# A change to a kernel

A Trainium2 kernel in raw Bass for eight cores. Each change is traced through the code before it is run; then its result is given, and at the end why.

## The inputs

From the reference program:

~~~python
D_MODEL = 2048
BATCH = 16
SEQ = 256
DEPTH = 1
DEC_BATCH = 4
DEC_SEQ = 2048
PAST_LEN = 256
GRID_W = 64
ATT_HEAD_DIM = 64
V_HEAD_DIM = 2 * ATT_HEAD_DIM
ATT_WIDTH = D_MODEL // 2
N_ATT_HEADS = ATT_WIDTH // V_HEAD_DIM
QK_WIDTH = N_ATT_HEADS * 2 * ATT_HEAD_DIM
SGU_WIDTH = D_MODEL // 2
SGU_GROUP_DIM = 128
N_SGU_GROUPS = SGU_WIDTH // SGU_GROUP_DIM
CHUNK = 128
MIX_WIDTH = ATT_WIDTH + SGU_WIDTH
IN_WIDTH = 2 * QK_WIDTH + ATT_WIDTH + 2 * SGU_WIDTH
D_FF = 4 * D_MODEL
Q_BLOCK = 128
ROPE_BASE = 10000.0
EPS = 1e-6
kernel_name = "hybrid_diffattn_sgu_dit_step"
def setup_inputs(seed: int = 0) -> dict:
    key = jax.random.key(seed)
    ks = jax.random.split(key, 24)
    f32 = jnp.float32
    nrm = lambda k, s, sc: jax.random.normal(k, s, f32) * sc
    L, D = DEPTH, D_MODEL
    return {
        "x_prompt": nrm(ks[0], (BATCH, SEQ, D), 1.0),
        "x_sample": nrm(ks[1], (DEC_BATCH, DEC_SEQ, D), 1.0),
        "cache_k": nrm(ks[2], (DEC_BATCH, L, PAST_LEN, N_ATT_HEADS, 2, ATT_HEAD_DIM), 1.0),
        "cache_v": nrm(ks[3], (DEC_BATCH, L, PAST_LEN, N_ATT_HEADS, V_HEAD_DIM), 1.0),
        "c": nrm(ks[4], (DEC_BATCH, D), 1.0),
        "c_ctx": nrm(ks[5], (D,), 1.0),
        "w_ada": nrm(ks[6], (L, D, 6 * D), 0.5 * D ** -0.5),
        "b_ada": nrm(ks[7], (L, 6 * D), 0.02),
        "norm1_w": 1.0 + nrm(ks[8], (L, D), 0.02),
        "norm2_w": 1.0 + nrm(ks[9], (L, D), 0.02),
        "w_in": nrm(ks[10], (L, D, IN_WIDTH), D ** -0.5),
        "q_norm_w": 1.0 + nrm(ks[11], (L, ATT_HEAD_DIM), 0.02),
        "k_norm_w": 1.0 + nrm(ks[12], (L, ATT_HEAD_DIM), 0.02),
        "lambda_q1": nrm(ks[13], (L, ATT_HEAD_DIM), 0.1),
        "lambda_k1": nrm(ks[14], (L, ATT_HEAD_DIM), 0.1),
        "lambda_q2": nrm(ks[15], (L, ATT_HEAD_DIM), 0.1),
        "lambda_k2": nrm(ks[16], (L, ATT_HEAD_DIM), 0.1),
        "subln_w": 1.0 + nrm(ks[17], (L, V_HEAD_DIM), 0.02),
        "sgu_norm_w": 1.0 + nrm(ks[18], (L, SGU_WIDTH), 0.02),
        "w_s": nrm(ks[19], (L, N_SGU_GROUPS, CHUNK, CHUNK), CHUNK ** -0.5),
        "b_s": 1.0 + nrm(ks[20], (L, N_SGU_GROUPS, CHUNK), 0.01),
        "w_o": nrm(ks[21], (L, MIX_WIDTH, D), MIX_WIDTH ** -0.5),
        "w_ff1": nrm(ks[22], (L, D, D_FF), D ** -0.5),
        "w_ff2": nrm(ks[23], (L, D_FF, D), D_FF ** -0.5),
    }
~~~

## The kernel

This version passes the check below. Parts that the changes do not touch are left out, as marked.

~~~python
import heapq
import math
from collections import deque
import numpy as np
import concourse.bass as bass
import concourse.mybir as mybir
from concourse.bass_utils import run_bass_kernel_spmd
F32 = mybir.dt.float32
BF16 = mybir.dt.bfloat16
AF = mybir.ActivationFunctionType
ALU = mybir.AluOpType
AX = mybir.AxisListType
D = 2048
NCORES = 8
EPS = 1e-6
LAM_INIT = 0.8 - 0.6 * math.exp(-0.3 * 0)
NTOK = 1536
K = 1024
SB = 16512
SBEND = 229344
NGRAN = 57400
ENGS = ("pe", "act", "dve", "pool", "sp")
LN_SET = "natural_log_exp_and_others"
GELU_SET = "gelu_apprx_tanh_and_others"
PE_SWITCH = 100.0
DMA_RATE = 315.0
ADA_SLACK = 2000.0
DMA_LAT = 1900.0
LAT = {"pe": 330.0, "act": 200.0, "dve": 150.0, "pool": 200.0}
class Node:
    __slots__ = ("eng", "dma", "sem", "val", "snap")
class Ev:
    __slots__ = ("done", "cbs")
    def __init__(self):
        self.done = False
        self.cbs = []
    def then(self, f):
        if self.done:
            f()
        else:
            self.cbs.append(f)
    def fire(self):
        self.done = True
        cbs, self.cbs = self.cbs, []
        for f in cbs:
            f()
class Pool:
    def __init__(self, S, items=()):
        self.S = S
        self.free = deque(items)
        self.want = []
        self.held = set()
    def give(self, x):
        for r in self.want:
            if r[0] == "fix" and x in r[2]:
                r[2].discard(x)
                if not r[2]:
                    self.want.remove(r)
                    self.S.wake(r[3], None)
                return
        self.free.append(x)
        self.serve()
    def serve(self):
        while self.free:
            best = None
            for r in self.want:
                if r[0] == "any" and (best is None or r[1] < best[1]):
                    best = r
            if best is None:
                return
            self.want.remove(best)
            self.S.wake(best[3], self.free.popleft())
    def ask(self, th):
        self.S.seq += 1
        self.want.append(("any", (th.prio, self.S.seq), None, th))
        self.serve()
    def ask_fixed(self, th, items):
        missing = set(items)
        for x in items:
            if x in self.free:
                self.free.remove(x)
                missing.discard(x)
        if not missing:
            self.S.wake(th, None)
        else:
            self.want.append(("fix", 0, missing, th))
class Thread:
    __slots__ = ("gen", "prio", "end")
class Sched:
    def __init__(self, nc):
        self.nc = nc
        self.eng = {"pe": nc.tensor, "act": nc.scalar, "dve": nc.vector, "pool": nc.gpsimd, "sp": nc.sync}
        self.esem = {e: nc.alloc_semaphore("c_" + e) for e in ENGS}
# ... lines 94 to 119 left out
    def sbuf(self, name, shape, dt, off):
        h = self.nc.alloc_sbuf_tensor_at(name, list(shape), dt, offset=off)
        a = h[:]
        size = 2 if dt == BF16 else 4
        row = int(np.prod(shape[1:]))
        assert off % 32 == 0 and off + row * size <= SBEND, (name, off)
        self.tens[a.tensor.name] = ("s", off, row, size)
        return a
    def psum(self, name):
        a = self.nc.alloc_psum_tensor(name, [128, 4096], F32)[:]
        self.tens[a.tensor.name] = ("p", 4096)
        return a
    def banks_of(self, ap):
        size = 2 if ap.dtype == BF16 else 4
        row = 16384 // size
        lo = ap.offset % row
        hi = lo + sum(st * (n - 1) for st, n in ap.ap[1:])
        return range(lo * size // 2048, hi * size // 2048 + 1)
# ... lines 138 to 160 left out
    def add(self, eng, fn, reads=(), writes=(), key=None, dr=(), dw=()):
# ... lines 162 to 228 left out
        E = self.eng[eng]
# ... lines 230 to 241 left out
        if dma:
            name = "d_" + key
            if name not in self.sems:
                self.sems[name] = self.nc.alloc_semaphore(name)
# ... lines 246 to 273 left out
        return nd
    def at(self, dt, f):
        self.seq += 1
        heapq.heappush(self.heap, (self.now + dt, self.seq, f))
    def post(self, eng, cost, emit, lat, mode=None, nbytes=0, prio=None):
        ev = Ev()
        self.seq += 1
        heapq.heappush(self.q[eng], (self.prio if prio is None else prio, self.seq, ev, cost, emit, lat, mode, nbytes))
        self.backlog[eng] += cost
        self.at(0, lambda: self.dispatch(eng))
        return ev
# ... lines 285 to 295 left out
        def end():
            self.busy[eng] = False
            if nbytes:
                self.transfer(eng, nbytes, ev)
            else:
                self.at(lat, ev.fire)
            self.dispatch(eng)
        self.at(cost, end)
    def transfer(self, ring, nbytes, ev):
        self.dma_advance()
        self.rings[ring].append([float(nbytes), ev, float(nbytes)])
        self.dma_plan()
    def shares(self):
        act = [k for k, r in self.rings.items() if r]
        tot = sum(self.rings[k][0][2] for k in act)
        return {k: DMA_RATE * self.rings[k][0][2] / tot for k in act}
    def dma_advance(self):
        for k, v in self.shares().items():
            self.rings[k][0][0] -= (self.now - self.dma_t) * v
        self.dma_t = self.now
# ... lines 316 to 322 left out
        def tick():
            if ver != self.dma_ver:
                return
            self.dma_advance()
            for r in self.rings.values():
                if r and r[0][0] <= 1.0:
                    self.at(DMA_LAT, r.popleft()[1].fire)
            self.dma_plan()
        self.at(max(left, 0.0), tick)
    def wake(self, th, val):
        self.at(0, lambda: self.step(th, val))
    def spawn(self, gen, prio):
        th = Thread()
        th.gen, th.prio, th.end = gen, prio, Ev()
        self.live += 1
        self.wake(th, None)
        return th.end
    def step(self, th, val):
        while True:
# ... lines 342 to 368 left out
            n = [len(left)]
            def one():
                n[0] -= 1
                if n[0] == 0:
                    self.wake(th, None)
# ... lines 374 to 376 left out
    def run(self):
        while self.heap:
            t, _, f = heapq.heappop(self.heap)
            self.now = t
            f()
        assert self.live == 0, "threads that wait for ever: %d" % self.live
    def pick(self, costs):
        return min(costs, key=lambda e: max(self.until[e], self.now) + self.backlog[e] + costs[e])
    def is_ps(self, ap):
        return self.tens[ap.tensor.name][0] == "p"
    def mm(self, ops, mode="full", cost=None, prio=None):
        def fn(e):
            for o, l, r, st, sp in ops:
                ins = e.matmul(o, lhsT=l, rhs=r, start=st, stop=sp, skip_group_check=True)
            return ins
        if cost is None:
            cost = sum(count(o[2]) / 2.4 + 2.5 for o in ops) * 1.01
        return self.post("pe", cost, lambda: self.add("pe", fn, reads=[x for o in ops for x in (o[1], o[2])],
                                                      writes=[o[0] for o in ops]), LAT["pe"], mode=mode, prio=prio)
    def tr(self, ops, ident):
        def fn(e):
            for o, i in ops:
                ins = e.transpose(o, i, ident)
            return ins
        return self.post("pe", 57.0 * len(ops), lambda: self.add("pe", fn, reads=[o[1] for o in ops] + [ident],
                                                                 writes=[o[0] for o in ops]), LAT["pe"], mode="full")
    def cact(self, n, aps=0, accum=False):
        return (170 if n > 64 else 205) + 0.833 * n + 93 * aps + (190 if accum else 0)
    def cdve(self, aps, n, two=False, scal=0, accum=False):
        b16 = all(a.dtype == BF16 for a in aps)
        ps = any(self.is_ps(a) for a in aps)
        if two:
            f = 2 if b16 else 1
        elif ps:
            f = 2 if b16 else 1
        else:
            f = 2 if scal or not b16 else 4
        return (140 + n / f + (120 if ps and scal else 0)) / 0.96 + (85 if accum else 0)
    def act(self, out, in_, func, bias=0.0, scale=1.0, accum=None):
        rd = [in_] + [x for x in (bias, scale) if not isinstance(x, float)]
        kw = {} if accum is None else {"accum_out": accum}
        return self.post("act", self.cact(count(in_), len(rd) - 1, accum is not None), lambda: self.add(
            "act", lambda e: e.activation(out=out, in_=in_, func=func, bias=bias, scale=scale, **kw),
            reads=rd, writes=[out] + ([accum] if accum is not None else [])), LAT["act"])
    def acts(self, ops, cost, table=()):
        def emit():
            if table:
                self.nc.scalar.preload_act_table_set(table[0])
            for out, in_, func, bias, scale in ops:
                rd = [in_] + [x for x in (bias, scale) if not isinstance(x, float)]
                self.add("act", lambda e: e.activation(out=out, in_=in_, func=func, bias=bias, scale=scale), reads=rd, writes=[out])
            if table:
                self.nc.scalar.preload_act_table_set(table[1])
        return self.post("act", cost, emit, LAT["act"])
    def table(self, name):
        return self.post("act", 1300.0, lambda: self.nc.scalar.preload_act_table_set(name), 0.0)
    def tt(self, out, a, b, op, eng="dve"):
        if eng == "any":
            eng = self.pick({"dve": self.cdve((out, a, b), count(a), two=True), "pool": 150 + 2.5 * count(a)})
        cost = self.cdve((out, a, b), count(a), two=True) if eng == "dve" else 150 + 2.5 * count(a)
        return self.post(eng, cost, lambda: self.add(eng, lambda e: e.tensor_tensor(out=out, in0=a, in1=b, op=op),
                                                     reads=[a, b], writes=[out]), LAT[eng])
    def ts(self, out, a, s1, s2, op0, op1=ALU.bypass):
        rd = [a] + [x for x in (s1, s2) if x is not None and not isinstance(x, float)]
        kw = {} if s2 is None else {"op1": op1}
        return self.post("dve", self.cdve((out, a), count(a), scal=len(rd) - 1), lambda: self.add(
            "dve", lambda e: e.tensor_scalar(out=out, in0=a, scalar1=s1, scalar2=s2, op0=op0, **kw), reads=rd, writes=[out]), LAT["dve"])
    def affine(self, out, a, scale, bias):
# ... lines 445 to 456 left out
        return self.ts(out, a, scale, bias, ALU.mult, ALU.add)
    def stt(self, out, a, s, b, op0, op1, accum=None):
        rd = [a, b] + ([s] if not isinstance(s, float) else [])
        kw = {} if accum is None else {"accum_out": accum}
        return self.post("dve", (140 + count(a)) / 0.96 + (85 if accum is not None else 0), lambda: self.add(
            "dve", lambda e: e.scalar_tensor_tensor(out=out, in0=a, scalar=s, in1=b, op0=op0, op1=op1, **kw),
            reads=rd, writes=[out] + ([accum] if accum is not None else [])), LAT["dve"])
    def copy(self, out, a, eng="any"):
        if eng == "any":
            eng = self.pick({"act": self.cact(count(a)), "dve": self.cdve((out, a), count(a))})
        if eng == "act":
            return self.act(out, a, AF.Copy)
        return self.post("dve", self.cdve((out, a), count(a)), lambda: self.add(
            "dve", lambda e: e.tensor_copy(out=out, in_=a), reads=[a], writes=[out]), LAT["dve"])
    def red(self, out, a):
        return self.post("dve", (140 + count(a)) / 0.96, lambda: self.add(
            "dve", lambda e: e.tensor_reduce(out=out, in_=a, axis=AX.X, op=ALU.add), reads=[a], writes=[out]), LAT["dve"])
    def recip(self, out, a):
        return self.post("dve", 200.0, lambda: self.add("dve", lambda e: e.reciprocal(out=out, in_=a), reads=[a], writes=[out]), LAT["dve"])
    def memset(self, a, v):
        return self.post("dve", (70 + count(a)) / 0.96, lambda: self.add("dve", lambda e: e.memset(a, v), writes=[a]), LAT["dve"])
    def load(self, out, src, key, cast=False, dr=(), prio=None, parts=1):
        if parts > 1:
            n = out.shape[1] // parts
            left = [parts]
            ev = Ev()
            def one():
                left[0] -= 1
                if not left[0]:
                    ev.fire()
            for i in range(parts):
                self.load(out[:, i * n:(i + 1) * n], src[:, i * n:(i + 1) * n], "%s_%d" % (key, i), cast, dr, prio).then(one)
            return ev
        eng = "pool" if cast else "sp"
        nb = 128 * count(src) * 4 if src.ap[0][1] == 128 else 4 * int(np.prod([n for _, n in src.ap]))
        return self.post(eng, 600.0 if cast else 450.0, lambda: self.add(
            eng, lambda e: e.dma_start(out=out, in_=src), writes=[out], key=key, dr=dr), 0, nbytes=nb, prio=prio)
    def store(self, dst, in_, key, dw=(), prio=None, rows=128):
        nb = rows * count(in_) * (2 if in_.dtype == BF16 else 4)
        return self.post("sp", 450.0, lambda: self.add(
            "sp", lambda e: e.dma_start(out=dst, in_=in_), reads=[in_], key=key, dw=dw), 0, nbytes=nb, prio=prio)
    def turn(self, out, in_, key, sbuf_src=True, dr=(), prio=None):
        n = count(out)
        return self.post("sp", 300.0 + 1.7 * n, lambda: self.add(
            "sp", lambda e: e.dma_start_transpose(out=out, in_=in_), reads=[in_] if sbuf_src else [], writes=[out], key=key, dr=dr),
            0, nbytes=n * 256 * 2, prio=prio)
    def wait_all_stores(self, keys):
        for k in keys:
            nd = self.nodes[self.dlast[k]]
            if self.known["sp"].get(nd.sem, 0) < nd.val:
                self.nc.sync.wait_ge(self.sems[nd.sem], nd.val)
def count(ap):
    return int(np.prod([n for _, n in ap.ap[1:]]))
def bview(ap, dims):
    return bass.AP(ap.tensor, ap.offset, [list(ap.ap[0])] + [list(d) for d in dims])
def flat(ap):
    n = len(ap.shape)
    if n == 2:
        return ap
    names = "abcd"[:n - 1]
    return ap.rearrange("p %s -> p (%s)" % (" ".join(names), " ".join(names)))
def build_program():
    nc = bass.Bass("TRN2", target_bir_lowering=False)
    def din(name, shape):
        return nc.dram_tensor(name, list(shape), F32, kind="ExternalInput").ap()
    def dout(name, shape):
        return nc.dram_tensor(name, list(shape), F32, kind="ExternalOutput").ap()
    xp = din("xp", [512, D]); xs = din("xs", [2048, D])
    ck = din("ck", [256, 1024]); cv = din("cv", [256, 1024])
    cT = din("cT", [128, 16, 2])
    wa0 = din("wa0", [8, 128, 8192]); wa1 = din("wa1", [32, 128, 4096])
    bcol = din("bcol", [128, 4, 16, 2]); brow = din("brow", [16, 16, 32])
    nwc = din("nwc", [128, 2, 16, 2])
    wqkv = din("wqkv", [12, 128, 4096])
    wg = din("wg", [4, 128, 4096]); wu = din("wu", [8, 128, 2048]); wo = din("wo", [4, 128, 8192])
    wf1 = din("wf1", [32, 128, 4096]); wf2 = din("wf2", [32, 128, 4096])
    qkw = din("qkw", [128, 4, 64]); lamv = din("lamv", [128, 4, 64])
    sublnw = din("sublnw", [128, 128]); sgunw = din("sgunw", [128, 8])
    wsT = din("wsT", [128, 1024]); bsb = din("bsb", [128, 1024])
    ident = din("ident", [128, 128]); selsum = din("selsum", [128, 2])
    rcos = din("rcos", [128, 16, 64]); rsin = din("rsin", [128, 16, 64])
    yp = dout("yp", [512, D]); ys = dout("ys", [1024, D]); sk = dout("sk", [512, 1024]); sv = dout("sv", [512, 1024])
    gsc = nc.dram_tensor("gsc", [2, 2, D], F32).ap()
    gpart = nc.dram_tensor("gpart", [2, 8, 4, 2, 256], F32).ap()
    attd = nc.dram_tensor("attd", [12, 128, 8, 128], BF16).ap()
    x1d = nc.dram_tensor("x1d", [12, 128, D], F32).ap()
    def xrows(tt):
        return xp[tt * 128:(tt + 1) * 128, :] if tt < 4 else xs[(tt - 4) * 128:(tt - 3) * 128, :]
    def yrows(tt):
        return yp[tt * 128:(tt + 1) * 128, :] if tt < 4 else ys[(tt - 4) * 128:(tt - 3) * 128, :]
    S = Sched(nc)
    PS = S.psum("ps")
    PSB = PS.bitcast(BF16)
    banks = Pool(S, range(8))
    def bank(j):
        return PS[:, j * 512:(j + 1) * 512]
    def bank16(j):
        return PSB[:, j * 1024:(j + 1) * 1024]
    o = [0]
    def const(name, shape, dt=F32):
        size = int(np.prod(shape[1:])) * (2 if dt == BF16 else 4)
        a = S.sbuf(name, shape, dt, SB + o[0])
        o[0] += (size + 31) // 32 * 32
        return a
# ... lines 561 to 566 left out
    qkw_t = const("qkw_t", [128, 4, 64])
# ... lines 568 to 573 left out
    assert o[0] <= 6 * K, o[0]
    cosq = S.sbuf("cosq", [128, 8, 64], BF16, SB + 6 * K); sinq = S.sbuf("sinq", [128, 8, 64], BF16, SB + 7 * K)
    cosk = S.sbuf("cosk", [128, 16, 64], BF16, SB + 8 * K); sink = S.sbuf("sink", [128, 16, 64], BF16, SB + 10 * K)
    hT = S.sbuf("hT", [128, 16, NTOK], BF16, SB + 14 * K)
    h2T = hT
    hO = S.sbuf("hO", [128, 16, 1024], BF16, SB + 62 * K)
    def hts(kc, tt, n=1):
        if tt < 12:
            return hT[:, kc, tt * 128:(tt + n) * 128]
        return hO[:, kc, (tt - 12) * 128:(tt - 12 + n) * 128]
    wring = [S.sbuf("wr%d" % i, [128, 16, 256], BF16, SB + (94 + 8 * i) * K) for i in range(3)]
    SLOT = 28864
    b0 = SB + 118 * K
    KT, QT, VV = [], [], []
    for i in range(2):
        b = b0 + i * SLOT
        KT.append(S.sbuf("KT%d" % i, [128, 22, 2, 128], BF16, b))
        QT.append(S.sbuf("QT%d" % i, [128, 12, 2, 128], BF16, b + 11264))
        VV.append(S.sbuf("VV%d" % i, [128, 22, 2, 130], BF16, b + 11264 + 6144))
    slot1 = b0 + SLOT
    z1 = b0 + 2 * SLOT
    p1 = z1 + 16 * K
    sqs = Pool(S, [S.sbuf("sq%d" % i, [128, 512], F32, z1 + i * 2048) for i in range(2)])
    t1s = Pool(S, [S.sbuf("t1", [128, 512], F32, z1 + 4096)])
    t2s = Pool(S, [S.sbuf("t2", [128, 512], F32, z1 + 6144)])
    kr = [S.sbuf("kr%d" % i, [128, 512], BF16, z1 + 8192 + i * 1024) for i in range(8)]
    krs = Pool(S, range(8))
    Pt = [S.sbuf("P%d" % i, [128, 2, 1024], BF16, p1 + i * 4096) for i in range(3)]
    Ps = Pool(S)
    modl = S.sbuf("modl", [128, 256], F32, p1 + 12 * K)
    ots = Pool(S, [S.sbuf("ot%d" % i, [128, 256], F32, p1 + (13 + i) * K) for i in range(2)])
    on = [S.sbuf("on%d" % i, [128, 256], BF16, p1 + 15 * K + i * 512) for i in range(4)]
    ons = Pool(S, range(4))
    ada = [S.sbuf("ada%d" % i, [128, 16, 512], BF16, b) for i, b in enumerate((SB + 62 * K, SB + 78 * K, b0))]
    adas = Pool(S, range(3))
    xt = [S.sbuf("xt%d" % i, [128, D], F32, b) for i, b in enumerate((p1, p1 + 8 * K, slot1))]
    xts = Pool(S, range(3))
    xn = [S.sbuf("xn%d" % i, [128, D], BF16, slot1 + (8 + 4 * i) * K) for i in range(5)]
    xns = Pool(S, range(5))
    mod0 = S.sbuf("mod0", [128, 512], F32, z1)
    cT_t = S.sbuf("cT_t", [128, 16, 2], F32, z1 + 2048)
    cE_t = S.sbuf("cE_t", [128, 16, 2], F32, z1 + 2048 + 128)
    lam_t = S.sbuf("lam_t", [128, 4, 64], F32, z1 + 2304)
    lam_p = S.sbuf("lam_p", [128, 2, 64], F32, z1 + 3328)
    tab_s = S.sbuf("tab_s", [128, 16, 64], F32, z1 + 4096)
    tab_c = S.sbuf("tab_c", [128, 16, 64], F32, z1 + 8192)
    def evs(n):
        return [Ev() for _ in range(n)]
    def link(op, ev):
        op.then(ev.fire)
        return op
    def rsqrt(out, in_, scale):
        return S.acts([(out, in_, AF.Ln, epsc[:, 0:1], scale), (out, out, AF.Exp, 0.0, -0.5)], 480.0)
    EARLY = 6
    PO, RP, CH, NX, EG = True, 20, 20, 18, 11
    ada_ev, xev, xnev, raw_ev = [evs(4) for _ in range(8)], evs(20), evs(20), evs(EARLY)
    mod_ev, h_ev = evs(4), evs(4)
    sc_ev, ident_ev, const_ev, tab_ev, lam_ev = Ev(), Ev(), Ev(), Ev(), Ev()
    group_ev = {}
    W0 = {k: Ev() for k in "qkv"}
    xbuf, xnbuf = {}, {}
    def loads0():
        def ada_load(u):
            j = yield adas
            adabuf[u] = j
            for i in range(4):
                c = slice(i * 2048, (i + 1) * 2048)
                link(S.load(flat(ada[j])[:, c], wa0[u][:, c], "big%d_%d" % (j, i), cast=True), ada_ev[u][i])
        def w_load(i):
            link(S.load(flat(wring[i]), wqkv[i], "wr%d" % i, cast=True, parts=4), W0["qkv"[i]])
        yield from ada_load(0)
        link(S.load(identb, ident, "ident", cast=True), ident_ev)
        yield from ada_load(1)
        w_load(0)
        yield from ada_load(2)
        w_load(1)
        for u in range(3, 8):
            yield from ada_load(u)
        adabuf_ev.fire()
        w_load(2)
    adabuf = {}
    adabuf_ev = Ev()
    def loads1():
        yield link(S.load(cT_t, cT, "cT"), Ev())
        S.memset(epsc, EPS)
        a = S.memset(scT, 0.0)
        yield S.act(cE_t, cT_t, AF.Exp, scale=-1.0)
        yield S.act(cE_t, cE_t, AF.Ln, bias=1.0)
        yield [a, S.act(cE_t, cE_t, AF.Exp, scale=-1.0)]
        yield link(S.tt(scT[:, :, 0:2], cT_t, cE_t, ALU.mult), sc_ev)
    def x_loads():
        def one(tt):
            j = yield xts
            xbuf[tt] = j
            q = tt >= EARLY
            link(S.load(xt[j], xrows(tt), "x%s%d" % ("q" if q else "", j), cast=q), xev[tt])
        for tt in range(2):
            yield from one(tt)
        yield [S.load(bcol_t, bcol, "bcol"), S.load(nw_t, nwc, "nwc"), S.load(sel_t, selsum, "sel")]
        const_ev.fire()
        for tt in range(2, EARLY):
            yield from one(tt)
        ops = [S.load(qkw_t, qkw, "qkw"), S.load(lam_t, lamv, "lamv"), S.load(subw, sublnw, "subw"), S.load(sgw, sgunw, "sgw"),
               S.load(tab_c, rcos, "rcos"), S.load(tab_s, rsin, "rsin")]
        S.spawn(tables(ops), 28)
        yield adabuf_ev
        for tt in range(EARLY, 20):
            yield from one(tt)
    def tables(ops):
        yield ops
        done = []
        for (dst, src, n, w) in ((cosq, tab_c, 8, 0), (cosk, tab_c, 16, 2), (sinq, tab_s, 8, 1), (sink, tab_s, 16, 3)):
            done.append(S.tt(dst, src[:, 0:n, :], qkw_t[:, w:w + 1, :].to_broadcast([128, n, 64]), ALU.mult))
        done.append(S.ts(subw, subw, 1.0 - LAM_INIT, None, ALU.mult))
        yield [S.tt(lam_p[:, j, :], lam_t[:, 2 * j, :], lam_t[:, 2 * j + 1, :], ALU.mult) for j in range(2)]
        st = yield stats
        yield S.red(st[:, 0:2], lam_p)
        yield S.act(st[:, 2:4], st[:, 0:2], AF.Exp)
        yield S.tt(neglam, st[:, 3:4], st[:, 2:3], ALU.subtract)
        yield S.ts(neglam, neglam, -LAM_INIT, None, ALU.add)
        stats.give(st)
        yield done
        tab_ev.fire()
    def ada_mm(W, b, n, ks=range(16)):
        return S.mm([(b[32 * (kc % 4):32 * (kc % 4) + 32, 0:n], scT[:, kc, :], W[:, kc, :], kc < 4, kc >= 12) for kc in ks],
                    mode="col", cost=0.108 * n * len(ks))
    def ada_cols(mod, b, n, ch, k0, which):
        m = n // 128
        yield S.mm([(b[:, i * 2:i * 2 + 2], mod[:, i * 128:(i + 1) * 128], sel_t, i == 0, i == m - 1) for i in range(m)],
                   mode="f32", cost=110.0 * m)
        src = b[:, 0:2 * m].rearrange("p (k r) -> p k r", r=2)
        bc = bcol_t[:, 2 * which + ch, k0:k0 + m, :]
        A, B = (A1, S1) if which == 0 else (A2, S2)
        if ch == 0:
            yield S.tt(B[:, k0:k0 + m, :], src, bc, ALU.add)
        else:
            yield S.tt(modc[:, 0:m, :], src, bc, ALU.add)
            yield S.stt(A[:, k0:k0 + m, :], modc[:, 0:m, :], 1.0, nw_t[:, which, k0:k0 + m, :], ALU.add, ALU.mult)
    def ada0():
# ... lines 713 to 725 left out
    def norm_x(tt):
        yield xev[tt]
        b = xbuf[tt]
        j = yield xns
        st = yield stats
        yield S.act(xn[j], xt[b], AF.Square, accum=st[:, 0:1])
        yield rsqrt(st[:, 1:2], st[:, 0:1], 1.0 / D)
        yield S.affine(xn[j], xt[b], st[:, 1:2], None)
        xts.give(b)
        stats.give(st)
        xnbuf[tt] = j
        xnev[tt].fire()
    def early_tile(tt):
        yield [xnev[tt], ident_ev]
        src = xn[xnbuf[tt]]
# ... lines 741 to 750 left out
    def early_mod():
        for b in range(4):
            yield [mod_ev[b]] + raw_ev
            ops = []
            for t0, n, r in ((0, 4, 0), (4, EARLY - 4, 1)):
                for kc in range(b * 4, b * 4 + 4):
                    ops.append(S.affine(hts(kc, t0, n), hts(kc, t0, n), A1[:, kc, r:r + 1], S1[:, kc, r:r + 1]))
            yield ops
            h_ev[b].fire()
    def late_group(t0, n):
# ... lines 761 to 763 left out
        def out(j, k2, op):
            yield op
            ops = []
            for kc in (2 * k2, 2 * k2 + 1):
                c = (kc % 2) * n * 128
                ops.append(S.affine(hts(kc, t0, n), bank16(j)[:, c:c + n * 128], A1[:, kc, r:r + 1], S1[:, kc, r:r + 1]))
            yield ops
            banks.give(j)
        for k2 in range(8):
            j = yield banks
            op = S.tr([(bank16(j)[:, (c * n + i) * 128:(c * n + i + 1) * 128], xn[xnbuf[t0 + i]][:, (2 * k2 + c) * 128:(2 * k2 + c + 1) * 128])
                       for c in range(2) for i in range(n)], identb)
            ends.append(S.spawn(out(j, k2, op), EG))
        yield op
        for i in range(n):
            xns.give(xnbuf[t0 + i])
        yield ends
        group_ev[t0].fire()
    KTev = [evs(11) for _ in range(4)]
    QTev = [evs(6) for _ in range(4)]
    VVev = [evs(11) for _ in range(4)]
    proj_end, att_end, sc_end, av_done = evs(4), evs(5), evs(5), evs(5)
    chains = {p: [] for p in range(4)}
    for e in (att_end, sc_end, av_done):
        e[4].fire()
    def chain_qk(b, kind, t0, p, op):
        s = p % 2
        g8 = lambda a: a.rearrange("p (g d) -> p g d", d=64)
        yield op
        z = bank(b)
        sq = yield sqs
        st = yield stats
# ... lines 796 to 807 left out
        yield rsqrt(st, st, 1.0 / 64)
        rb = bview(st, ((1, 8), (0, 64)))
        if t0 < 4:
            yield S.tt(g8(sq), g8(z), rb, ALU.mult)
            if p > 0:
                t1s.give(z)
            else:
                banks.give(b)
            stats.give(st)
            kj = yield krs
            wi = 0 if kind == "q" else 2
            ops = [S.tt(g8(kr[kj]), g8(sq), bview(qkw_t[:, wi, :], ((0, 8), (1, 64))), ALU.mult)]
            if kind == "k":
                kf = yield t2s
                for hf in range(2):
                    ops.append(S.tt(bview(kf[:, hf * 16:hf * 16 + 1], ((64, 8), (32, 2), (1, 16))),
                                    bview(sq[:, hf * 32:hf * 32 + 1], ((64, 8), (16, 2), (1, 16))),
                                    bview(qkw_t[:, wi, hf * 32:hf * 32 + 1], ((0, 8), (16, 2), (1, 16))), ALU.mult))
            yield ops
            sqs.give(sq)
            if kind == "k":
                S.store(sk[t0 * 128:(t0 + 2) * 128, p * 256:(p + 1) * 256].rearrange("(t p) n -> p t n", p=128),
                        kf.rearrange("p (t n) -> p t n", t=2), "sk").then(lambda: t2s.give(kf))
        else:
            sqs.give(sq)
            if not early:
                kj = yield krs
                yield S.tt(g8(kr[kj]), g8(z), rb, ALU.mult)
                banks.give(b)
            yield S.spawn(rope(kr[kj], kind, t0 - 4, rb if early else None), 23 if p else RP + (1 if kind == 'q' else 0))
            stats.give(st)
        dst = QT[s] if kind == "q" else KT[s]
        yield att_end[p - 2 if p >= 2 else 4]
        yield S.turn(dst[:, t0:t0 + 2].rearrange("p t h n -> p (t h) n"), kr[kj], "kr%d" % kj)
        krs.give(kj)
        (QTev if kind == "q" else KTev)[p][t0 // 2].fire()
    def rope(zn, kind, ti, rb=None):
        t1 = yield t1s
        t2 = yield t2s
        ct, sn = (cosq, sinq) if kind == "q" else (cosk, sink)
        ops = [S.tt(bview(t1, ((256, 2), (64, 4), (1, 64))), bview(zn, ((256, 2), (64, 4), (1, 64))),
                    bview(ct[:, ti, :], ((64, 2), (0, 4), (1, 64))), ALU.mult, eng="any" if PO else "dve")]
        d3 = ((256, 2), (64, 4), (1, 32))
        for hf in range(2):
            ops.append(S.tt(bview(t2[:, hf * 32:hf * 32 + 1], d3), bview(zn[:, 32 - hf * 32:33 - hf * 32], d3),
                            bview(sn[:, ti, hf * 32:hf * 32 + 1], ((64, 2), (0, 4), (1, 32))), ALU.mult))
        yield ops
        if rb is None:
            yield S.tt(zn, t1, t2, ALU.add, eng="any")
        else:
            yield S.tt(t1, t1, t2, ALU.add, eng="any")
            yield S.tt(zn.rearrange("p (g d) -> p g d", d=64), t1.rearrange("p (g d) -> p g d", d=64), rb, ALU.mult)
        t1s.give(t1)
        t2s.give(t2)
    def chain_v(b, t0, p, op):
        s = p % 2
        yield [op, att_end[p - 2 if p >= 2 else 4]]
        dst = VV[s][:, t0:t0 + 2, :, 0:128]
        v4 = lambda a: a.rearrange("p (t h d) -> p t h d", t=2, h=2)
        sv_rows = sv[t0 * 128:(t0 + 2) * 128, p * 256:(p + 1) * 256].rearrange("(t p) n -> p t n", p=128) if t0 < 4 else None
        if t0 < 4:
            vf = yield t2s
            yield S.copy(vf, bank(b))
            banks.give(b)
            yield S.copy(dst, v4(vf))
        else:
            yield S.copy(dst, v4(bank(b)))
            banks.give(b)
        VVev[p][t0 // 2].fire()
        if t0 < 4:
            S.store(sv_rows, vf.rearrange("p (t n) -> p t n", t=2), "sk").then(lambda: t2s.give(vf))
    def cached(p):
        s = p % 2
        yield att_end[p - 2 if p >= 2 else 4]
        ops = [S.memset(VV[s][:, :, :, 128:130], 1.0)]
        for t in range(2):
            ops.append(S.load(VV[s][:, 20 + t, :, 0:128], cv[t * 128:(t + 1) * 128, p * 256:(p + 1) * 256].rearrange("p (h d) -> p h d", d=128),
                              "cv%d" % t, cast=True))
        kj = yield krs
        ops.append(S.load(kr[kj].rearrange("p (t n) -> p t n", t=2), ck[:, p * 256:(p + 1) * 256].rearrange("(t p) n -> p t n", p=128),
                          "ck", cast=True))
        yield ops
        VVev[p][10].fire()
        yield S.turn(KT[s][:, 20:22].rearrange("p t h n -> p (t h) n"), kr[kj], "kr%d" % kj)
        krs.give(kj)
        KTev[p][10].fire()
    def spawn_chain(b, kind, t0, p, op):
        g = chain_v(b, t0, p, op) if kind == "v" else chain_qk(b, kind, t0, p, op)
        chains[p].append(S.spawn(g, CH if p == 0 else 22))
    def proj_bank(W, kind, t0, p):
        b = yield banks
        for i in range(2):
            for k0 in range(0, 16, 4):
                op = S.mm([(bank(b)[:, i * 256:(i + 1) * 256], hts(kc, t0 + i), W[:, kc, :], kc == 0, kc == 15) for kc in range(k0, k0 + 4)])
        spawn_chain(b, kind, t0, p, op)
        return op
    w_free = Pool(S)
    v0_end = Ev()
    def proj0():
# ... lines 907 to 921 left out
        for t0 in range(0, EARLY, 2):
            yield from proj_bank(wring[2], "v", t0, 0)
        for t0 in range(EARLY, 20, 2):
            g = max(x for x in group_ev if x <= t0)
            yield group_ev[g]
            for k, kind in enumerate("qkv"):
# ... lines 928 to 930 left out
                if kind == "q" and t0 == 10:
                    op.then(lambda: w_free.give(0))
                if kind == "k" and t0 == 18:
                    op.then(lambda: w_free.give(1))
        op.then(v0_end.fire)
        op.then(proj_end[0].fire)
    ORD = "kqv"
    wev = {}
# ... lines 939 to 942 left out
    def w_loads():
        for p, k in blocks:
            j = yield w_free
            wslot[p, k] = j
            link(S.load(flat(wring[j]), wg[k] if p == 4 else wqkv[3 * p + "qkv".index(k)], "wr%d" % j, cast=True, parts=4), wev[p, k])
    def proj(p):
        yield [proj_end[p - 1]]
        chains[p].append(S.spawn(cached(p), 21))
        for k in ORD:
            yield wev[p, k]
            j = wslot[p, k]
            for t0 in range(0, 12 if k == "q" else 20, 2):
                op = yield from proj_bank(wring[j], k, t0, p)
            op.then(lambda j=j: w_free.give(j))
        op.then(proj_end[p].fire)
    ada_end, ada_mm_end = Ev(), Ev()
    def ada1():
        def row_sums(c, u, stores):
            yield stores
            yield gtok
            b = brs[u % 2]
            yield [S.load(b, brow[:, c * 8 + u, :], "br%d" % (u % 2)), S.load(gp, bass.AP(gpart.tensor, (c * 8 + u) * 2048, [[32, 16], [512, 4], [1, 32]]), "gp", dr=[("gp", c, u, r) for r in range(2)])]
            gst = yield gsts
            yield S.red(gst, bview(gp, ((1, 32), (32, 4))))
            gtok.give(0)
            yield S.tt(gst, gst, b, ALU.add)
            yield [S.store(gsc[c, r, u * 256:(u + 1) * 256].rearrange("(b n) -> b n", n=32), gst[r * 8:r * 8 + 8, :], "gst%d" % r,
                           dw=[("gsc", c, u, r)], rows=8) for r in range(2)]
            gsts.give(gst)
        gtok = Pool(S, [0])
        ends = []
        def tiles(i0, i1, w, name, m):
            nxt = S.load(flat(w), wa1[i0], name, cast=True, parts=4)
            for i in range(i0, i1):
                chunk, u = divmod(i, 8)
                ld = nxt
                yield ld
                yield ADA_SLACK
                j = yield banks
                yield ada_mm(w, bank(j), 256)
                if i < i1 - 1:
                    nxt = S.load(flat(w), wa1[i + 1], name, cast=True, parts=4)
                yield S.copy(m, bank(j)[:, 0:256])
                if chunk < 2:
                    yield from ada_cols(m, bank(j), 256, chunk, u * 2, 1)
                    banks.give(j)
                else:
# ... lines 990 to 1005 left out
    O = [bank(4), bank(5)]
# ... lines 1007 to 1023 left out
        t0 = q0 // 128
# ... lines 1025 to 1028 left out
    def attention(p):
# ... lines 1030 to 1075 left out
        for i0 in range(0, len(items), 4):
# ... lines 1077 to 1089 left out
            left = [2]
            def one():
                left[0] -= 1
                if left[0] == 0:
                    Stok.give(0)
# ... lines 1095 to 1127 left out
    UORD = (6, 7, 0, 1, 2, 3, 4, 5)
    GORD = [(nb, t0) for nb in range(2) for t0 in (4, 6, 8, 10, 0, 2)]
# ... lines 1130 to 1134 left out
    def gate_load(i, g):
        return S.load(g, bass.AP(gsc.tensor, i * 2 * D, [[0, 128], [D, 2], [1, D]]), "g%d" % i, cast=True,
                      dr=[("gsc", i, u, r) for u in range(8) for r in range(2)])
    def gates():
        yield proj_end[3]
        def out(j, t0, nb, op):
            yield op
            r = rawa[:, t0:t0 + 2, :] if t0 < 4 else rawb[:, t0 - 4:t0 - 2, :]
            yield S.copy(r[:, :, nb * 256:(nb + 1) * 256], bank(j).rearrange("p (t n) -> p t n", t=2))
            banks.give(j)
            rawd[t0][nb].fire()
            rawd[t0 + 1][nb].fire()
        ends = []
        last = {nb: max(i for i, x in enumerate(GORD) if x[0] == nb) for nb in range(4)}
        for n, (nb, t0) in enumerate(GORD):
# ... lines 1150 to 1171 left out
        ops = [S.load(flat(bs_t), bsb, "bsb")]
        def first_gate():
            yield ada_end
            link(gate_load(0, g1_t), g1_ev)
# ... lines 1176 to 1183 left out
    def wu_go(gi, j):
        wubuf[gi] = j
        link(S.load(flat(wu_t[j]), wu[gi], "wu%d" % j, cast=True, parts=2), wu_ev[gi])
    def chains_end(p):
        ev = Ev()
        def wait():
            yield proj_end[p]
            yield chains[p]
            ev.fire()
        S.spawn(wait(), 50)
        return ev
# ... lines 1195 to 1200 left out
            def part(tt, st):
                yield rawd[tt]
                yield S.act(raw[tt], raw[tt], AF.Gelu_apprx_tanh, accum=st[:, 0:1])
                if S.pick({"act": S.cact(1024, 0, True), "dve": 1300.0}) == "act":
                    yield S.act(gn[:, tt, :], raw[tt], AF.Square, accum=st[:, 2:3])
                else:
                    yield S.stt(gn[:, tt, :], raw[tt], 1.0, raw[tt], ALU.mult, ALU.mult, accum=st[:, 2:3])
                yield S.ts(st[:, 3:4], st[:, 0:1], 1.0 / 1024, None, ALU.mult)
                yield S.tt(st[:, 4:5], st[:, 3:4], st[:, 3:4], ALU.mult)
                yield S.stt(st[:, 5:6], st[:, 2:3], 1.0 / 1024, st[:, 4:5], ALU.mult, ALU.subtract)
# ... lines 1211 to 1220 left out
            def tail(tt, st):
                yield S.ts(gn[:, tt, :], raw[tt], st[:, 3:4], st[:, 6:7], ALU.subtract, ALU.mult)
                stats.give(st)
# ... lines 1224 to 1267 left out
    def wo_loads():
        yield gn_ev
        for tt in range(12):
            j = yield atts
            atbuf[tt] = j
            yield att_ev[tt // 2]
            link(S.turn(att_t[j], attd[tt].rearrange("p h d -> p (h d)"), "at%d" % j, sbuf_src=False, dr=[("att", tt, h) for h in range(8)]), at_ev[tt])
    def xw_loads():
        yield mix_end
        for tt in range(12):
            j = yield xws
            xwbuf[tt] = j
            link(S.load(xw[j], xrows(tt), "xw%d" % j), xw_ev[tt])
    def wo_thread():
        yield u_end
        def out(j, tt, nb, op):
            r = 0 if tt < 4 else 1
            c = slice(nb * 512, (nb + 1) * 512)
            yield [op, g1_ev]
            tw = yield tms
            yield S.tt(tw, bank(j), g1_t[:, r, c], ALU.mult)
            banks.give(j)
            yield xw_ev[tt]
            b = xwbuf[tt]
            yield S.tt(xw[b][:, c], xw[b][:, c], tw, ALU.add)
            tms.give(tw)
        for tt in range(12):
# ... lines 1295 to 1322 left out
        yield S.act(xm[j], xw[b], AF.Square, accum=st[:, 0:1])
# ... lines 1324 to 1330 left out
    def mod2(tb):
        yield h2raw[tb * 4:tb * 4 + 4] + [ada_end]
        r = 0 if tb == 0 else 1
        yield [S.affine(hts(kc, tb * 4, 4), hts(kc, tb * 4, 4), A2[:, kc, r:r + 1], S2[:, kc, r:r + 1]) for kc in range(16)]
        h2_ev[tb].fire()
    def ln_again():
        yield mix_end
        yield S.table(LN_SET)
        ln_ev.fire()
# ... lines 1340 to 1351 left out
    FOLD = 3
    lent = {}
    def wf_loads():
        yield mix_end
        for k in order:
            if k[1] == 0 and k[0] == "1" and k[2] >= 2:
                yield [wo_end] + h2raw
                j = k[2]
                lent[k] = Ev()
            else:
                j = yield wfs
            wfbuf[k] = j
            link(S.load(wf_t[j], (wf1 if k[0] == "1" else wf2)[k[1] * 4 + k[2]], "wf%d" % j, cast=True), wf_ev[k])
    def ff():
        yield wo_end
        def out1(j, fc, tb, op):
            yield op
            rl = yield tms
            yield S.act(rl, bank(j), AF.Relu)
            banks.give(j)
            yield S.tt(aT[:, fc, tb * 512:(tb + 1) * 512], rl, rl, ALU.mult)
            tms.give(rl)
# ... lines 1374 to 1399 left out
        for rd in range(8):
# ... lines 1401 to 1407 left out
            for i, (j, f, tb) in enumerate(seq):
                k = ("1", rd, j)
                yield [wf_ev[k]] + ([h2_ev[tb]] if rd == 0 else [])
                W = wf_t[wfbuf[k]].rearrange("p (k n) -> p k n", k=16)
# ... lines 1412 to 1418 left out
            for nb in range(4):
                k = ("2", rd, nb)
                yield wf_ev[k]
                W = wf_t[wfbuf[k]].rearrange("p (k n) -> p k n", k=8)
# ... lines 1423 to 1436 left out
    for tt in range(20):
        S.spawn(norm_x(tt), NX)
    for tt in range(EARLY):
        S.spawn(early_tile(tt), 6)
    S.spawn(early_mod(), 5)
    for t0, n in ((6, 2), (8, 4), (12, 4), (16, 4)):
# ... lines 1443 to 1462 left out
    S.run()
    S.wait_all_stores([k for k in S.dlast if k[:3] == "acc" or k[:2] == "sk"])
    return nc
PM = np.arange(64).reshape(2, 2, 16).transpose(1, 0, 2).reshape(64)
PR = np.arange(64).reshape(2, 32)[::-1].reshape(64)
def _rope(order):
    freqs = (10000.0 ** (-np.arange(16, dtype=np.float32) / 16)).astype(np.float32)
    ar = (order // 64).astype(np.float32)[:, None] * freqs
    ac = (order % 64).astype(np.float32)[:, None] * freqs
    ang = np.concatenate([ar, ar, ac, ac], axis=-1)
    cos = np.cos(ang).astype(np.float32)
    sin = np.sin(ang).astype(np.float32)
    sgn = np.concatenate([-np.ones(16), np.ones(16), -np.ones(16), np.ones(16)]).astype(np.float32)
    lay = lambda a: np.ascontiguousarray(a[:, PM].reshape(16, 128, 64).transpose(1, 0, 2))
    return lay(cos), lay(sin * sgn)
def _pack(w, n):
    kk, nn = w.shape
    return np.ascontiguousarray(w.reshape(kk // 128, 128, nn // n, n).transpose(2, 1, 0, 3).reshape(nn // n, 128, kk // 128 * n))
_NC_CACHE = {}
def kernel(x_prompt, x_sample, cache_k, cache_v, c, c_ctx, w_ada, b_ada, norm1_w, norm2_w, w_in,
           q_norm_w, k_norm_w, lambda_q1, lambda_k1, lambda_q2, lambda_k2, subln_w, sgu_norm_w,
           w_s, b_s, w_o, w_ff1, w_ff2):
    f = lambda a: np.ascontiguousarray(np.asarray(a, dtype=np.float32))
    x_prompt, x_sample, cache_k, cache_v, c, c_ctx = map(f, (x_prompt, x_sample, cache_k, cache_v, c, c_ctx))
    rep = lambda a: np.ascontiguousarray(np.broadcast_to(a[None], (128,) + a.shape))
    colr = lambda v: np.repeat(v.reshape(16, 128).T[:, :, None], 2, axis=2)
    wa = f(w_ada)[0]
    ba = f(b_ada)[0].reshape(6, D)
    win = f(w_in)[0]
    dperm = lambda a: a.reshape(a.shape[:-1] + (16, 64))[..., PM].reshape(a.shape)
    a_sh1 = _pack(wa[:, 0:D], 512); a_sc1 = _pack(wa[:, D:2 * D], 512)
    wa0 = np.stack([x for b in range(4) for x in (a_sc1[b], a_sh1[b])])
    wa1 = np.concatenate([_pack(wa[:, ch * D:(ch + 1) * D], 256) for ch in (3, 4, 2, 5)])
    qkv = [_pack(dperm(win[:, 0:1024]), 256), _pack(dperm(win[:, 1024:2048]), 256), _pack(win[:, 2048:3072], 256)]
    wff2 = f(w_ff2)[0]
    qw, kw = f(q_norm_w)[0][PM], f(k_norm_w)[0][PM]
    sel = np.zeros((128, 2), np.float32)
    for j in range(4):
        sel[32 * j, 0] = 1.0
# ... lines 1502 to 1524 left out
        cos, sin = _rope(order)
# ... lines 1526 to 1539 left out
    outs = res.results
# ... lines 1541 to 1552 left out
~~~

## The check

Each version is built for the chip and then run in the instruction-level simulator with its race detector on. The run must end, and the outputs must be finite and agree with the reference within bounds. A version can fail by a data race, a semaphore race, a deadlock, NaN or inf, wrong values, a read of memory that it has not written, or a refusal by the build. The simulator fills memory that was never written with NaN and refuses most reads of bytes that still belong to an earlier tile. The race detector takes semaphore waits and drains, with what follows from them, as order. Queue order serves between TensorE's matmuls and transposes, except in the row-tile case below; on another engine it does not order a compute instruction's write after an earlier compute instruction's read, whatever the distance. It also counts as data races, when nothing orders them, two engines on one PSUM bank and 32-partition quadrant, reads included; two matmuls from different row tiles of one tiling mode into one bank and quadrant; and two Pool instructions in which different Q7 cores both read or both write the same 16 partitions, the cores being counted from each operand's start partition. A wait on an engine's compute instruction covers its earlier compute instructions. Most reads of SBUF or PSUM bytes last written under another tensor's name are refused, padding included.

## Change 1, to the kernel above

~~~diff
--- before.py
+++ after.py
@@ -25,6 +25,8 @@
 PE_SWITCH = 100.0
 DMA_RATE = 315.0
 ADA_SLACK = 2000.0
+ROW_SLACK = 6000.0
+STORE_SLACK = 6000.0
 DMA_LAT = 1900.0
 LAT = {"pe": 330.0, "act": 200.0, "dve": 150.0, "pool": 200.0}
 class Node:
@@ -596,6 +598,7 @@
     sqs = Pool(S, [S.sbuf("sq%d" % i, [128, 512], F32, z1 + i * 2048) for i in range(2)])
     t1s = Pool(S, [S.sbuf("t1", [128, 512], F32, z1 + 4096)])
     t2s = Pool(S, [S.sbuf("t2", [128, 512], F32, z1 + 6144)])
+    t3s = Pool(S, [S.sbuf("t3", [128, 512], F32, SB + 12 * K)])
     kr = [S.sbuf("kr%d" % i, [128, 512], BF16, z1 + 8192 + i * 1024) for i in range(8)]
     krs = Pool(S, range(8))
     Pt = [S.sbuf("P%d" % i, [128, 2, 1024], BF16, p1 + i * 4096) for i in range(3)]
@@ -625,7 +628,7 @@
     def rsqrt(out, in_, scale):
         return S.acts([(out, in_, AF.Ln, epsc[:, 0:1], scale), (out, out, AF.Exp, 0.0, -0.5)], 480.0)
     EARLY = 6
-    PO, RP, CH, NX, EG = True, 20, 20, 18, 11
+    PO, RP, CH, NX, EG = 1, 20, 20, 18, 11
     ada_ev, xev, xnev, raw_ev = [evs(4) for _ in range(8)], evs(20), evs(20), evs(EARLY)
     mod_ev, h_ev = evs(4), evs(4)
     sc_ev, ident_ev, const_ev, tab_ev, lam_ev = Ev(), Ev(), Ev(), Ev(), Ev()
@@ -674,10 +677,12 @@
         for tt in range(2, EARLY):
             yield from one(tt)
         ops = [S.load(qkw_t, qkw, "qkw"), S.load(lam_t, lamv, "lamv"), S.load(subw, sublnw, "subw"), S.load(sgw, sgunw, "sgw"),
-               S.load(tab_c, rcos, "rcos"), S.load(tab_s, rsin, "rsin")]
-        S.spawn(tables(ops), 28)
+               ]
         yield adabuf_ev
-        for tt in range(EARLY, 20):
+        for tt in range(EARLY, 14):
+            yield from one(tt)
+        S.spawn(tables(ops + [S.load(tab_c, rcos, "rcos", cast=True), S.load(tab_s, rsin, "rsin", cast=True)]), 15)
+        for tt in range(14, 20):
             yield from one(tt)
     def tables(ops):
         yield ops
@@ -783,6 +788,7 @@
     QTev = [evs(6) for _ in range(4)]
     VVev = [evs(11) for _ in range(4)]
     proj_end, att_end, sc_end, av_done = evs(4), evs(5), evs(5), evs(5)
+    outs = [t2s] + [t3s] * 3
     chains = {p: [] for p in range(4)}
     for e in (att_end, sc_end, av_done):
         e[4].fire()
@@ -818,7 +824,7 @@
             wi = 0 if kind == "q" else 2
             ops = [S.tt(g8(kr[kj]), g8(sq), bview(qkw_t[:, wi, :], ((0, 8), (1, 64))), ALU.mult)]
             if kind == "k":
-                kf = yield t2s
+                kf = yield outs[p]
                 for hf in range(2):
                     ops.append(S.tt(bview(kf[:, hf * 16:hf * 16 + 1], ((64, 8), (32, 2), (1, 16))),
                                     bview(sq[:, hf * 32:hf * 32 + 1], ((64, 8), (16, 2), (1, 16))),
@@ -827,7 +833,7 @@
             sqs.give(sq)
             if kind == "k":
                 S.store(sk[t0 * 128:(t0 + 2) * 128, p * 256:(p + 1) * 256].rearrange("(t p) n -> p t n", p=128),
-                        kf.rearrange("p (t n) -> p t n", t=2), "sk").then(lambda: t2s.give(kf))
+                        kf.rearrange("p (t n) -> p t n", t=2), "sk").then(lambda: S.at(STORE_SLACK if p else 0.0, lambda: outs[p].give(kf)))
         else:
             sqs.give(sq)
             if not early:
@@ -842,6 +848,7 @@
         krs.give(kj)
         (QTev if kind == "q" else KTev)[p][t0 // 2].fire()
     def rope(zn, kind, ti, rb=None):
+        yield tab_ev
         t1 = yield t1s
         t2 = yield t2s
         ct, sn = (cosq, sinq) if kind == "q" else (cosk, sink)
@@ -866,7 +873,7 @@
         v4 = lambda a: a.rearrange("p (t h d) -> p t h d", t=2, h=2)
         sv_rows = sv[t0 * 128:(t0 + 2) * 128, p * 256:(p + 1) * 256].rearrange("(t p) n -> p t n", p=128) if t0 < 4 else None
         if t0 < 4:
-            vf = yield t2s
+            vf = yield outs[p]
             yield S.copy(vf, bank(b))
             banks.give(b)
             yield S.copy(dst, v4(vf))
@@ -875,7 +882,7 @@
             banks.give(b)
         VVev[p][t0 // 2].fire()
         if t0 < 4:
-            S.store(sv_rows, vf.rearrange("p (t n) -> p t n", t=2), "sk").then(lambda: t2s.give(vf))
+            S.store(sv_rows, vf.rearrange("p (t n) -> p t n", t=2), "sk").then(lambda: S.at(STORE_SLACK if p else 0.0, lambda: outs[p].give(vf)))
     def cached(p):
         s = p % 2
         yield att_end[p - 2 if p >= 2 else 4]
@@ -951,7 +958,7 @@
         for k in ORD:
             yield wev[p, k]
             j = wslot[p, k]
-            for t0 in range(0, 12 if k == "q" else 20, 2):
+            for t0 in (0, 4, 6, 2, 8, 10) + (() if k == "q" else (12, 14, 16, 18)):
                 op = yield from proj_bank(wring[j], k, t0, p)
             op.then(lambda j=j: w_free.give(j))
         op.then(proj_end[p].fire)
@@ -962,6 +969,7 @@
             yield gtok
             b = brs[u % 2]
             yield [S.load(b, brow[:, c * 8 + u, :], "br%d" % (u % 2)), S.load(gp, bass.AP(gpart.tensor, (c * 8 + u) * 2048, [[32, 16], [512, 4], [1, 32]]), "gp", dr=[("gp", c, u, r) for r in range(2)])]
+            yield ROW_SLACK
             gst = yield gsts
             yield S.red(gst, bview(gp, ((1, 32), (32, 4))))
             gtok.give(0)
~~~

### Trace

1. Hunks in order.
   - Constants `ROW_SLACK` and `STORE_SLACK` are added.
   - A pool `t3s` holds one buffer `t3`, 2048 bytes at SB+12K.
   - `PO` goes from `True` to `1`.
   - `x_loads`: the loads of `tab_c` and `tab_s` move from the sp queue, after x tile 5, to the pool queue, after x tile 13. `tables` gets priority 15 instead of 28.
   - `outs = [t2s] + [t3s] * 3` is added. `kf` and `vf` come from `outs[p]` and are returned `STORE_SLACK` later for p>0.
   - `rope` first yields `tab_ev`.
   - `proj(p)` visits t0 in the order 0, 4, 6, 2, 8, 10, and then 12 to 18 for k and v.
   - `row_sums` gains a delay before `gsts`.

2. Space for `t3`. `sink` starts at SB+10K with 16·64·2 = 2048 bytes, so it ends at SB+12K. `t3` covers SB+12K to SB+14K, and `hT` starts at SB+14K. The constants are bounded by `assert o[0] <= 6 * K`. The fit is exact and no printed tensor overlaps it. Its first access is a DVE or ACT write (`kf` or `vf`), which covers all 512 columns: the two `hf` halves of `kf` write 8·2·16 = 256 elements each.

3. Recycling of `t3`. Could a lambda return the buffer to the wrong pool or return it twice? `p` is a parameter of each chain and is not rebound. Each `kf` or `vf` has one store and one give. For p=1 there are two k chains and two v chains with t0<4, so four users pass through one slot. Each waits for a store and 6000 ns. `S.at` with 0.0 is legal for p=0. No hold cycle appears.

4. `PO` is used only as a truth value in `"any" if PO else "dve"`, so 1 behaves as `True`.

5. New order in `proj`. For q the list has 0, 4, 6, 2, 8, 10: six values, as in `range(0, 12, 2)`. With the tail there are ten values, as in `range(0, 20, 2)`. Each fires `QTev`, `KTev` or `VVev` by index t0//2, so the order of firing changes and the set does not. The last `op` still carries `w_free.give` and `proj_end[p]`. How `attention` orders its waits is left out.

6. `yield ROW_SLACK` is a float, a form that `tiles` already uses with `yield ADA_SLACK`. `gtok` is held across it, so `gp` is not reloaded before `red`. The `br` buffer alternates on u%2 and its next load also sits behind `gtok`. However, the `tt` that reads `b` is posted only once `red` has finished, after `gtok.give(0)`. The u+2 load needs another full `gtok` round, which now takes 6000 ns longer. That favours safety.

7. Table loads: legality and engines. `cast=True` selects the pool queue, F32 to F32 from DRAM to SBUF. The Trainium skill's DMA page ties casts to SWDGE, but a plain copy is legal there too. The keys are unchanged and each is used once.

8. Table buffers: who else owns these bytes? `tab_s` is at z1+4096 with 16·64·4 = 4096 bytes, so it covers z1+4096 to 8192, all of `t1` and `t2`. `tab_c` covers z1+8192 to 12288. `kr[i]` sits at z1+8192+1024·i, so `tab_c` is exactly `kr[0]` to `kr[3]`. No pool guards this: `t1s`, `t2s` and `krs = Pool(S, range(8))` are all free from the start. Before the change the tables were loaded after x tile 5 and consumed long before any chain. That ordering by time is what the change moves.

9. When do the loads come now? `adabuf_ev` fires when unit 7 of `ada` has its buffer. Then `w_load(2)` (2 MB) and x tiles 6 to 13 (eight of 1 MB) go to the pool queue, with the tables after them. At 315 bytes per ns the x tiles alone take about 27 us behind the last ada unit. The early h tiles (0 to 5) are complete once `mod_ev[3]` fires, soon after that last unit. `w_load(0)` and `w_load(1)` landed earlier. One bank of projection is 32 matmuls of 256 columns, about 3.5 us.

10. So do p=0 chains touch `kr` and `t2` before the tables load and multiply? The first lines of `proj0` are left out, so the exact point where it starts is not visible. The printed part waits for `group_ev` only for t0 >= 6. The new `yield tab_ev` in `rope` indicates that chains are meant to reach that line before the tables exist. No printed line makes `chain_qk` or `chain_v` wait for them earlier.

11. Trace t0=0, q, p=0. `kj = yield krs` gives 0. `kr[0]` is written and then turned, with no `tab_ev` on this path. For k, `kf = yield outs[p]` is `t2`, inside `tab_s`. For v, `vf` is also `t2`. These are free to write between the load of `tab_s` and the multiply by it.

12. Trace t0=4, where ti=0. In the non-early branch `kj = yield krs`, then `S.tt(g8(kr[kj]), g8(z), rb, ALU.mult)` writes `kr[kj]`. `rope` then stops at `yield tab_ev` while holding the slot. The pool is FIFO over 0 to 7. With the early q chains first, q at t0=4 takes slot 2, which is z1+10240 to 11264, inside `tab_c`. In any order, the waiting chains (q and k at t0=4, then 6, 8 and on) collect several of the eight slots, so some of 0 to 3 are held. The hidden `early` branch also hands `kr[kj]` to `rope`.

13. Follow it forward. The load of `tab_c` is then emitted and overwrites `kr[0]` to `kr[3]`. `S.load` has no knowledge of `krs`. A dependency tracked in `add` (left out) could order the DMA after the earlier `kr` write, but not keep its content. `tables` multiplies, `tab_ev` fires, and `rope` reads `zn = kr[2]`, whose bytes were last written under the name `tab_c`. That read is refused. In the mirror case, a chain writes `kr[1]` or `t2` after the load, and `tables` reads `tab_c` or `tab_s` over foreign bytes, with the same refusal.

14. Could the tables deadlock? Tile 13 needs an `xt` slot, freed by the norm of tile 10. That needs an `xn` slot, and tiles 6 to 10 fill five once the early tiles are done. No dependence on `rope` shows. `tables` also asks `stats`, whose size is left out, while waiting chains hold entries. A cycle cannot be shown.

15. Weighing. `t3`, the orders and the delays close. The moved table loads share bytes with `t1`, `t2` and `kr[0]` to `kr[3]`, and the only new wait stands after the `kr` write in the chain. What could save it is an unseen wait on `tab_ev` at the head of `proj0` or in the hidden lines of `chain_qk`, since some unseen line may use that event. That wait would make the one in `rope` superfluous. The forecast is a refused read of bytes last written under another tensor's name, with wrong values as the lesser possibility.

Verdict before the run: it reads memory that it has not written, or goes out of bounds (chance of passing: 35 in 100).

### Result

The version read memory that it had not written, or went out of bounds.

~~~text
RuntimeError: Attempt to read data for sbuf tensor tab_s_141 (id: 104) accessed memory that's potentially conflicting with
  - t2_105 (line 123, 
~~~

## Trying a fix

Step 13's mirror case is the message: sinq's multiply reads `tab_s`, whose bytes `t2`, a p=0 `kf` or `vf`, overwrote. Step 8's `kr[0]` to `kr[3]` share `tab_c`. The same slip: `lam_t` and `lam_p`, z1+2304 to 3840, lie in `sq1`, and the later `yield ops` delays their use. Ownership until consumption is needed.

~~~diff
--- before.py
+++ after.py
@@ -601,5 +601,5 @@
     t3s = Pool(S, [S.sbuf("t3", [128, 512], F32, SB + 12 * K)])
     kr = [S.sbuf("kr%d" % i, [128, 512], BF16, z1 + 8192 + i * 1024) for i in range(8)]
-    krs = Pool(S, range(8))
+    krs = Pool(S, range(4, 8))
     Pt = [S.sbuf("P%d" % i, [128, 2, 1024], BF16, p1 + i * 4096) for i in range(3)]
     Ps = Pool(S)
@@ -679,8 +679,9 @@
         ops = [S.load(qkw_t, qkw, "qkw"), S.load(lam_t, lamv, "lamv"), S.load(subw, sublnw, "subw"), S.load(sgw, sgunw, "sgw"),
                ]
+        le = S.spawn(lams(ops), 28)
         yield adabuf_ev
         for tt in range(EARLY, 14):
             yield from one(tt)
-        S.spawn(tables(ops + [S.load(tab_c, rcos, "rcos", cast=True), S.load(tab_s, rsin, "rsin", cast=True)]), 15)
+        S.spawn(tables([le, S.load(tab_c, rcos, "rcos", cast=True), S.load(tab_s, rsin, "rsin", cast=True)]), 15)
         for tt in range(14, 20):
             yield from one(tt)
@@ -690,4 +691,11 @@
         for (dst, src, n, w) in ((cosq, tab_c, 8, 0), (cosk, tab_c, 16, 2), (sinq, tab_s, 8, 1), (sink, tab_s, 16, 3)):
             done.append(S.tt(dst, src[:, 0:n, :], qkw_t[:, w:w + 1, :].to_broadcast([128, n, 64]), ALU.mult))
+        yield done
+        for i in range(4):
+            krs.give(i)
+        tab_ev.fire()
+    def lams(ops):
+        yield ops
+        done = []
         done.append(S.ts(subw, subw, 1.0 - LAM_INIT, None, ALU.mult))
         yield [S.tt(lam_p[:, j, :], lam_t[:, 2 * j, :], lam_t[:, 2 * j + 1, :], ALU.mult) for j in range(2)]
@@ -699,5 +707,4 @@
         stats.give(st)
         yield done
-        tab_ev.fire()
     def ada_mm(W, b, n, ks=range(16)):
         return S.mm([(b[32 * (kc % 4):32 * (kc % 4) + 32, 0:n], scT[:, kc, :], W[:, kc, :], kc < 4, kc >= 12) for kc in ks],
@@ -789,5 +796,5 @@
     VVev = [evs(11) for _ in range(4)]
     proj_end, att_end, sc_end, av_done = evs(4), evs(5), evs(5), evs(5)
-    outs = [t2s] + [t3s] * 3
+    outs = [t3s] * 4
     chains = {p: [] for p in range(4)}
     for e in (att_end, sc_end, av_done):
~~~

Chains then leave `tab_s` alone, since p=0 outputs use `t3` and `rope` takes `t1` and `t2` after `tab_ev`. Slots 0 to 3 of `krs` appear only after the multiplies, and the lambda work again follows its own early loads. Risks are four `kr` slots holding back chains that keep banks, a left-out early use of SB+12K, and left-out uses of `t1s`. The table loads need tile 10's norm, which precedes those later chains, so a deadlock looks unlikely. Chance of passing: 77 in 100.

The patched version passed the check.

The run confirms that the patched version passes (it was not run on a chip), not each hunk alone. The patch cures the fault. In the cause, "sinq's multiply reads" is wrong: `src[:, 0:8, :]` ends at z1+6144, where `t2` starts, so `sink` meets `t2`. No message showed the `lam_t` slip. Given up are `t2` for the p=0 outputs and four `kr` slots until the products end. `lam_t` and `lam_p` still share `sq1` with no printed event guarding them.

## Why change 1 failed

The rule comes from the check: most reads of bytes last written under another tensor's name are refused. So every user of an overlay's bytes has to be kept off from the load until the last product. In the kernel before the change no printed event did that. The overlay rested on early loads and modelled time, unless a left-out line waits. For the lambda buffers the same rule applies: their products have to be done before `sq1` is first used, and the change put the table loads in front of those products. No run showed that clash by itself. By the code a chip would multiply k or v data in as sines, which is harm (not run).

The trace in hindsight. The forecast was right. Step 8 decided it with the byte ranges of the tables, step 11 found the unguarded `t2` writes, and step 13's "mirror case" is the reported event. The route step 13 followed first, `zn = kr[2]` read after the load of `tab_c`, is not what the message shows. The `tab_c` products are posted before the `tab_s` ones, and the message names no `kr` buffer.

Step 12's "In any order" is not shown for t0=4 alone: slots taken as q, k at t0=0, 2, 4 would leave 4 and 5 held there. Its "then 6, 8 and on" carries the claim: q and k at t0=6 and 8 would take 0 and 1 among their slots if these have been given back in order. Whether those chains start before the load of `tab_c` is not shown. Steps 10, 12 and 14 lean on left-out lines.

Step 15's doubt is settled: no hidden wait kept the `t2` write away. Whether the `kr` overlap also fails stays open. The patched version keeps both overlays but holds slots 0 to 3 back and sends the p=0 outputs to `t3`. The trace did not list `sq1`, which `lam_t` and `lam_p` share, among the buffers that the later `yield ops` exposes.

To carry over. When a load into a buffer that overlays pooled scratch is moved later, list every user of those bytes, and check that an event, and not only modelled time, holds each of them until the last read of the overlay. Do the same for other work that waits on the same list of loads.
